# A change to a kernel

A Trainium2 kernel in raw Bass. Each change is traced through the code before it is run; then its result is given, and at the end why.

## The inputs

From the reference program:

~~~python
D_MODEL = 2048
BATCH = 1
SEQ = 256
DEPTH = 2
N_A_LAYERS = DEPTH // 2
N_B_LAYERS = DEPTH - N_A_LAYERS
SSM_WIDTH = D_MODEL // 2
SSM_GROUP = 16
SSM_GROUPS = SSM_WIDTH // SSM_GROUP
SSM_STATE = 64
DT_MIN = 0.001
DT_MAX = 0.1
N_HEADS = 16
HEAD_DIM = 128
N_KV_HEADS = 4
HEADS_PER_KV = N_HEADS // N_KV_HEADS
ATTN_WIDTH = N_HEADS * HEAD_DIM
KV_WIDTH = N_KV_HEADS * HEAD_DIM
N_BRANCH = 3
CMP_BLOCK = 32
CMP_STRIDE = 16
SEL_BLOCK = 64
N_SELECT = 16
WINDOW = 512
Q_BLOCK = 64
B_IN_WIDTH = ATTN_WIDTH * (1 + N_BRANCH) + N_BRANCH * N_HEADS
LN_EPS = 1e-5
DEEPNORM_ALPHA = (2 * DEPTH) ** 0.25
DEEPNORM_BETA = (8 * DEPTH) ** -0.25
MASK_VALUE = -1e30
FORCE_SCORE = 1e6
DEPTH_2 = 1
DIFF_WIDTH = D_MODEL // 2
SB_WIDTH = D_MODEL - DIFF_WIDTH
DIFF_QK_DIM = 64
DIFF_V_DIM = 2 * DIFF_QK_DIM
DIFF_HEADS = DIFF_WIDTH // DIFF_V_DIM
SB_HEAD_DIM = 128
SB_HEADS = SB_WIDTH // SB_HEAD_DIM
D_FF = 4 * D_MODEL
ROPE_THETA = 500000.0
ROPE_FRACTION_DEN = 4
BLOCK_Q = 128
def setup_inputs(seed=0):
    out = dict(first_inputs(seed))
    for name, value in second_inputs(seed + 1).items():
        if name != "x":
            out[name + "_2"] = value
    return out
def setup_inputs(seed=0):
    import zlib
    import numpy as np
    out = dict(_drawn_inputs(seed))
    spreads = {}
    factors = {'a_lam_re': 64.0,
     'a_b_re': 3.596,
     'a_b_im': 3.661,
     'a_c_re': 3.674,
     'a_c_im': 3.496,
     'a_b_glu': 38.178,
     'cmp_pos_k': 61.542,
     'cmp_pos_v': 8.0,
     'lambda_q1_2': 8.0,
     'lambda_k1_2': 8.0}
    for name, (base, spread) in spreads.items():
        noise = np.random.default_rng([zlib.crc32(name.encode()), seed]).standard_normal(out[name].shape)
        drawn = base * np.exp(spread * noise) if base else spread * noise
        out[name] = jnp.asarray(drawn.astype(out[name].dtype))
    for name, factor in factors.items():
        out[name] = (out[name] * factor).astype(out[name].dtype)
    return out
~~~

## The kernel

This version passes the check below. Parts that the changes do not touch are left out, as marked.

~~~python
import math
import numpy as np
import concourse.bass as bass
from concourse import mybir
F32 = mybir.dt.float32
F32R = mybir.dt.float32r
ALU = mybir.AluOpType
ACT = mybir.ActivationFunctionType
AX_X = mybir.AxisListType.X
P = 128
TOK = 256
NT = TOK // P
# ... lines 13 to 20 left out
NST = 32
PH, NB = 4, TOK // 4
QST = NST // 4
# ... lines 24 to 52 left out
ROTARY_AT = [(1, 6), (1, 7), (2, 1), (2, 3), (7, 3), (7, 7), (8, 3), (8, 5)]
# ... lines 54 to 62 left out
    def wait(self, value=None):
# ... lines 64 to 67 left out
_CONST = {}
# ... lines 69 to 75 left out
def constants():
    c = np.zeros((P, CONST_W), np.float32)
    def put(name, value):
        at, width = _CONST[name]
        c[:, at:at + width] = value.reshape(P, width)
# ... lines 81 to 103 left out
def build(nc, ins, out):
# ... lines 105 to 108 left out
    def at(name, shape, dt, offset):
        return nc.alloc_sbuf_tensor_at(name, shape, dt, offset=offset)
# ... lines 111 to 113 left out
    RAW = at("raw", [P, SLOTS, 2, COLS], F32, base)
    WHL = at("w_high_low", [P, 2, SPLIT, 2, COLS], F32R, base + 32 * K1)
    WH, WL = (WHL[:, part, :, :, :] for part in range(2))
    XX = at("x_high_low", [P, KT, 2, TOK], F32R, base + 64 * K1)
    XH, XL = (XX[:, :, part, :] for part in range(2))
    X = at("x_rows", [P, NT, DM], F32, base + 96 * K1)
    HH = at("h_high", [P, KT, TOK], F32R, base + 112 * K1)
    HL = at("h_low", [P, KT, TOK], F32R, base + 128 * K1)
    placed = {}
    def region(start, limit):
        place = [start]
        def take(name, shape, dt=F32):
            size = int(np.prod(shape[1:])) * 4
            t = at(name, shape, dt, base + place[0])
            placed[name] = base + place[0]
# ... lines 129 to 132 left out
    END = 207 * K1 + 500
# ... lines 134 to 143 left out
    STATS = at("ln_stats", [P, NT, 4, 6], F32, placed["param_rows"])
    CS = at("chunk_squares", [P, NT, 4], F32, placed["param_rows"] + 256)
    MV = small("mean_var", [P, NT, 2])
    LDT = at("log_dt_rows", [P, 2], F32, placed["mean_var"])
    RSTD = small("rstd", [P, 8])
    MHALF = small("minus_half", [P, 8])
    TINY = small("tiny", [P, 2])
    MS = small("mean_squares", [P, 8])
    HNC = small("head_gains", [P, 2])
    ssm = region(157 * K1, END)
    UT = ssm("u_cols", [P, CB, PH, NB])
    YT = ssm("y_cols", [P, CB, TOK])
    ZT = ssm("z_cols", [P, CB, TOK])
# ... lines 157 to 169 stand in the diff
    CXC = at("c_powers_compact", [P, 3, 2, QST, 16], F32, placed["z_cols"])
    BASE = at("rotation_base", [P, 2, NST, 16], F32, placed["transposed_tmp"])
    XF = [at("x_cols0", [P, KT // 2, TOK], F32, placed["u_cols"]), at("x_cols1", [P, KT // 2, TOK], F32, base + 112 * K1)]
    CX = [at(f"c_powers{i}", [P, PH, 2, QST, 2, 16], F32, base + (96 + 8 * i) * K1) for i in range(2)]
    GL = at("g_low", [P, CB, TOK], F32R, base + 96 * K1)
    core = region(112 * K1, 144 * K1)
    BT = core("b_rows", [P, QST, 2, P])
    BU = core("block_inputs", [P, 2, QST, NB])
    T1 = core("products_a", [P, 2, QST * NB])
    T2 = core("products_b", [P, 2, QST * NB])
    BB = core("b_powers", [P, 2, QST, PH, 2, 16])
    CC = core("c_compact", [P, 2, NST, 16])
# ... lines 182 to 191 left out
    KVC = at("kv_cmp", [P, 2, 2, CSTRIDE, TOK // CSTRIDE, 2, KVH], F32R, base + 112 * K1)
# ... lines 193 to 209 left out
    GT = at("gate_cols", [P, TOK], F32, placed["probs"])
    GW = at("gate_w", [P, KT, GATES], F32, base + kv_end)
    GWS = [at("gate_w_high", [P, KT, GATES], F32R, base + kv_end + 3 * K1),
           at("gate_w_low", [P, KT, GATES], F32R, base + kv_end + 6 * K1)]
    HN = at("normed_rows", [P, NT, DM], F32, base + 173 * K1)
    GB2 = at("gain_bias", [P, 2, DM], F32, base + 181 * K1)
    SQR = at("row_squares_out", [P, COLS], F32, base + 203 * K1)
# ... lines 217 to 226 left out
    SA, SB, SC = (at(f"stick_{x}", [P, 2, 384], F32, placed[y]) for x, y in zip("abc", ("probs_first", "probs_second", "mixed_cols")))
# ... lines 228 to 233 left out
    RD = at("root_diagonals", [P, NT, P], F32, placed["rotary_tmp"])
    LAM4 = at("lambda_rows", [P, 4, 64], F32, base + 206 * K1)
    LSM = at("lambda_small", [P, 8], F32, base + 207 * K1)
# ... lines 237 to 243 left out
    PAIRS = ACC + BANKS
# ... lines 245 to 247 left out
    slot_used = sem("slot_used")
    acc_free = sem("acc_free")
    act_part = sem("act_part")
# ... lines 251 to 267 left out
    zeroed = sem("zeroed")
    glu_bias = sem("glu_bias")
    ring_full, ring_read = sem("ring_full"), sem("ring_read")
    bb_ready, cx_first, cx_ready = sem("bb_ready"), sem("cx_first"), sem("cx_ready")
    bb_spread, cx_spread = sem("bb_spread"), sem("cx_spread")
    diag_ready, decay_ready = sem("diag_ready"), sem("decay_ready")
    inputs_read, scanned = sem("inputs_read"), sem("scanned")
# ... lines 275 to 315 left out
    def bu_fill(q, ri):
        return q_fill(q + 1) - 3 + ri
# ... lines 318 to 321 left out
    def _(sp):
# ... lines 323 to 341 left out
        for s in range(SLOTS):
            slot(U_AIN, s, rows_cols(A_IN, 2 * P * s, 0))
            if s in (1, 3, 4):
                x_piece(1 + (1, 3, 4).index(s))
# ... lines 346 to 391 left out
        for n in range(12):
            half, kind = divmod(n, 6)
# ... lines 394 to 407 left out
    def _(pe):
# ... lines 409 to 450 left out
        def tile_turn(first, n, rows=0):
            t, b = divmod(n, 4)
            if t:
                pe.wait_ge(tr_tmp, first + PORTIONS.index((0, 4 * b, 4)) + 1)
# ... lines 455 to 468 left out
        def transposes(first, rows, ready=None, i0=0, i1=8):
# ... lines 470 to 506 left out
        def c_turn(n):
# ... lines 508 to 512 left out
            for ri in range(2):
                for cb in range(4):
                    for w in range(2):
                        pick = ID.rearrange("p (s w c) -> p s w c", w=2, c=16)[:, :, w, :]
                        o = bank[64 * w:64 * w + 64, (4 * ri + cb) * 64:(4 * ri + cb + 1) * 64].rearrange("p (s c) -> p s c", c=16)
                        ins_ = nc.tensor.matmul(o, CN[:, ri, 4 * n + cb, :], pick, start=True, stop=True)
# ... lines 519 to 527 left out
        def u_turn():
            bank = ring(u_fill())
            pe.wait_ge(acc_free, 1)
            for st in range(QST):
                s4 = st % 4
                for k in range(PH):
                    ins_ = nc.tensor.matmul(bank[32 * k:32 * k + 32, st * NB:(st + 1) * NB], ID[:, 32 * s4:32 * s4 + 32],
                                            UT[:, st // 4, PH - 1 - k, :], start=True, stop=True)
            ins_.then_inc(ring_full, 1)
        def bu(q):
# ... lines 538 to 542 left out
            for ri in range(2):
                bank = ring(bu_fill(q, ri))
                for st in range(QST):
                    ins_ = nc.tensor.matmul(bank[:, st * NB:(st + 1) * NB], BT[:, st, ri, :], UP[q % 2][:, st, :],
                                            start=True, stop=True)
                ins_.then_inc(ring_full, 1)
        def taps(q):
            pe.wait_ge(cx_first, q + 1)
            pe.wait_ge(cx_spread, q + 1)
            bank = ring(tap_fill(q))
            for cb in range(2):
                for s4 in range(4):
                    st = 4 * cb + s4
                    for ri in range(2):
                        cols = BB[:, ri, st, 0, :, :].rearrange("p w c -> p (w c)")
                        o = bank[32 * s4:32 * s4 + 32, 96 * cb:96 * cb + 96].rearrange("p (d c) -> p d c", d=3)
# ... lines 559 to 564 stand in the diff
            y_ = BK[3].rearrange("p (b t) -> p b t", b=2)
            for cb in range(2):
                nc.tensor.matmul(y_[:, cb, :], DG[:, cb, :], UT[:, 2 * q + cb, :, :].rearrange("p i n -> p (i n)"),
                                 start=cb == 0, stop=False, skip_group_check=True)
            pe.wait_ge(ring_read, tap_fill(q) + 1)
            for cb in range(2):
                for d in range(3):
                    ins_ = nc.tensor.matmul(y_[:, cb, d * NB:3 * NB], KD[:, cb, d, :],
                                            UT[:, 2 * q + cb, 0:3 - d, :].rearrange("p i n -> p (i n)"),
                                            start=False, stop=False, skip_group_check=True)
            ins_.then_inc(taps_done, 1)
        def y(q):
            pe.wait_ge(hs_ready, q + 1)
            y_ = BK[3].rearrange("p (b t) -> p b t", b=2)
            for cb in range(2):
                for i in range(PH):
                    for ri in range(2):
                        for s4 in range(4):
                            st = 4 * cb + s4
                            late = i < PH - 1
                            ins_ = nc.tensor.matmul(y_[32 * s4:32 * s4 + 32, cb, i * NB + late:(i + 1) * NB],
                                                    CX[q % 2][:, i + 1 if late else 0, ri, st, :, :].rearrange("p w c -> p (w c)"),
                                                    H[:, ri, st, 0:NB - late], start=False, stop=ri == 1, skip_group_check=True)
            ins_.then_inc(y_full, 1)
        def beside(tau):
            if tau == 0:
                x_turn(1)
                params_turn(1)
            if tau == 2:
                x_turn(2)
            if tau == 3:
                x_turn(3)
            if tau == 7:
                c_turn(0)
                c_turn(1)
            if tau == 9:
                b_turn(0)
                u_turn()
            if tau == 10:
# ... lines 604 to 609 stand in the diff
                bu(1)
            if tau == 17:
                y(0)
            if tau == 18:
                taps(1)
            if tau == 21:
                b_turn(2)
            if tau == 22:
                bu(2)
            if tau == 23:
                y(1)
            if tau == 24:
                taps(2)
            if tau == 27:
                b_turn(3)
            if tau == 28:
                bu(3)
            if tau == 29:
# ... lines 628 to 633 stand in the diff
            beside(s)
        pe.wait_ge(split_done, TR_X + 8)
        for au in range(1, 4):
            gemm(U_AIN + au, G_AIN + au, "cols", extras=lambda s, au=au: beside(SLOTS * au + s))
        for n, (c, k) in enumerate(GLU_ORDER):
            if k == 0:
                pe.wait_ge(acc_free, G_GLU + c - 1)
            pe.wait_ge(h_ready, k + 1)
            tick(SLOTS * U_GLU + n, n, "cols", (G_GLU + c) % 2, 2 * k, k == 0, k == 3, HH, GL)
            if n == 2:
                y(3)
        for c in range(3):
# ... lines 646 to 661 left out
        for kv_ in range(2):
            for s4 in range(4):
                s = 4 * kv_ + s4
                pe.wait_ge(lo_ready, (U_KV + 3) * SLOTS + s + 1)
                for i8 in range(8):
                    i = 8 * s4 + i8
                    half, i16 = divmod(i, CSTRIDE)
# ... lines 669 to 798 left out
        def diff_scores(n):
            h = n % 4
            if h == 0:
                pe.wait_ge(acc_free, G_QKV + 6 * (n // 4) + 3)
                pe.wait_ge(rot_done, 4 * (n // 4) + 4)
                pe.wait_ge(zeroed, 7)
# ... lines 805 to 881 left out
        for n in range(12):
            j, kind = divmod(n, 6)
# ... lines 884 to 918 left out
        def wide(unit, free, pairs, ready=None, extras=None):
            for s in range(SLOTS):
# ... lines 921 to 924 left out
                for m in range(4):
                    if s == 0 and m % 2 == 0:
                        pe.wait_ge(acc_free, free[m // 2])
                    both = PAIRS[pairs[m // 2]][:, m % 2, :]
                    for j in range(2):
                        nc.tensor.matmul(both, WH[:, k, j, m * P:(m + 1) * P], XX[:, 2 * s + j, :, :].rearrange("p c t -> p (c t)"),
                                         start=s == 0 and j == 0, stop=False, skip_group_check=True)
                    for j in range(2):
                        ins_ = nc.tensor.matmul(both[:, 0:TOK], WL[:, k, j, m * P:(m + 1) * P], XH[:, 2 * s + j, :],
# ... lines 934 to 956 left out
    def _(act):
# ... lines 958 to 1007 left out
        def c_copy(n):
            bank = filled(C_FILL + n)
            for ri in range(2):
                ins_ = nc.scalar.activation(CC[:, ri, 16 * n:16 * n + 16, :].rearrange("p s c -> p (s c)"),
                                            bank[:, 256 * ri:256 * ri + 256], ACT.Copy, scale=-1.0 if ri else 1.0)
            ins_.then_inc(ring_read, 1)
        def c_spread(q):
            act.wait_ge(ring_read, C_FILL + q // 2 + 1)
            if q < 2:
                act.wait_ge(zeroed, 5)
# ... lines 1018 to 1023 left out
        def b_spread(q):
# ... lines 1025 to 1027 left out
            else:
                act.wait_ge(zeroed, 1)
# ... lines 1030 to 1034 left out
        def c_powers_spread(q):
            act.wait_ge(cx_ready, q + 1)
            for w in range(2):
                h = slice(64 * w, 64 * w + 64)
                ins_ = nc.scalar.activation(CX[q % 2][h, 1:4, :, :, w, :].rearrange("p k r s c -> p (k r s) c"),
                                            CXC[h, :, :, :, :].rearrange("p k r s c -> p (k r s) c"), ACT.Copy)
            ins_.then_inc(cx_spread, 1)
# ... lines 1042 to 1050 left out
        def bu_copy(q):
            if q:
                act.wait_ge(inputs_read, q)
            for ri in range(2):
                bank = filled(bu_fill(q, ri))
                nc.scalar.activation(BU[:, ri, :, :].rearrange("p s n -> p (s n)"), bank[:, :], ACT.Copy).then_inc(ring_read, 1)
        def taps_copy(q):
            bank = filled(tap_fill(q))
            if q:
                act.wait_ge(taps_done, q)
            else:
                act.wait_ge(zeroed, 2)
            for s4 in range(4):
                h = slice(32 * s4, 32 * s4 + 32)
                dst = KD.rearrange("p b d c -> p (b d) c")[h, :, 32 * s4:32 * s4 + 32]
                ins_ = nc.scalar.activation(dst, bank[h, 0:192].rearrange("p (a c) -> p a c", c=32), ACT.Copy)
            ins_.then_inc(ring_read, 1)
        def diagonals(q):
            if q:
                act.wait_ge(taps_done, q)
            for cb in range(2):
# ... lines 1072 to 1080 stand in the diff
            if au == 0:
                act.wait_ge(split_done, TR_X + 8)
            for b in range(2):
                ins_ = nc.scalar.activation(UT[:, 4 * au + 2 * b:4 * au + 2 * b + 2, :, :].rearrange("p m i n -> p (m i n)"),
                                            ACC[au][:, b, :], ACT.Copy)
            ins_.then_inc(acc_free, 1)
        def z_epilogue(zu):
            for b in range(2):
                if b == 0:
                    done(SLOTS * (zu + 3))
                nc.scalar.activation(ZT[:, 4 * zu + 2 * b:4 * zu + 2 * b + 2, :].rearrange("p m t -> p (m t)"),
                                     ACC[zu][:, b, :], ACT.Tanh, scale=0.5).then_inc(act_part, 1)
# ... lines 1093 to 1095 left out
        def beside(tau):
            if tau == 0:
                params_copy(1, 1)
                act.wait_ge(params_done, 1)
                nc.scalar.activation(SP[:, 0, :], PT[:, 1, 64:96], ACT.Exp).then_inc(tab_act, 1)
# ... lines 1101 to 1103 left out
            if tau == 1:
                act.wait_ge(tab_dve, 1)
                nc.scalar.activation(SP[:, 1, :], SP[:, 3, :], ACT.Exp)
                nc.scalar.activation(SP[:, 6, :], SP[:, 3, :], ACT.Exp, scale=float(PH)).then_inc(tab_act, 1)
            if tau == 2:
                act.wait_ge(tab_dve, 2)
                nc.scalar.activation(SP[:, 4:6, :], SP[:, 4:6, :], ACT.Sin, scale=SINK).then_inc(tab_act, 1)
                rounded(2, 4)
                x_cols(4, 6)
            if tau == 3:
                x_cols(6, 8)
                rounded(4, 6)
            if tau == 4:
                rounded(6, 8)
            if tau == 6:
                act.wait_ge(params_done, 2)
                diagonals(0)
# ... lines 1121 to 1127 stand in the diff
            if tau == 7:
                c_copy(0)
                c_copy(1)
                c_spread(0)
                c_spread(1)
            if tau == 8:
                u_copy(0)
                b_spread(0)
            if tau == 9:
                b_copy(0)
                u_turned()
            if tau == 10:
                c_powers_spread(0)
                bu_copy(0)
            if tau == 11:
                taps_copy(0)
                diagonals(1)
            if tau == 13:
                b_spread(1)
            if tau == 15:
                b_copy(1)
# ... lines 1149 to 1159 stand in the diff
            if tau == 19:
                b_spread(2)
            if tau == 21:
# ... lines 1163 to 1173 stand in the diff
            if tau == 25:
                b_spread(3)
            if tau == 27:
# ... lines 1177 to 1188 stand in the diff
                high(0)
            beside(tau)
        z_epilogue(1)
        assert seen[0] == 4 * SLOTS + LEAD, seen[0]
        high(0, 2)
        gelu(3)
        high(0, 3)
        for c in range(2):
            if c:
                high(0, 2)
            done(SLOTS * U_GLU + (6, 8)[c])
            for m in range(4):
# ... lines 1201 to 1228 left out
        def kvc_high(n):
            for k in range(4):
                b, half = divmod(k, 2)
# ... lines 1232 to 1238 left out
        unit(first=lambda: kvc_high(0))
        unit(first=lambda: kvc_high(1))
        unit(first=lambda: half_copy(U_KV + 2, G_KV + 2, flat(KS[:, 0:2, :])))
# ... lines 1242 to 1252 left out
        unit(first=comp_rows, extras=comp_hidden)
        unit(first=lambda: half_copy(U_KV + 4, G_KV + 3, VS[:, 0, :]))
        unit(first=lambda: half_copy(U_KV + 5, G_KV + 4, flat(KW[:, 0:2, :])))
        unit(first=lambda: half_copy(U_KV + 6, G_KV + 5, VW[:, 0, :]))
# ... lines 1257 to 1326 left out
        def row_square(i):
            t, c = divmod(i, 4)
# ... lines 1329 to 1344 left out
        def qkv_epilogue(n):
            j, kind = divmod(n, 6)
# ... lines 1347 to 1408 left out
        for n in range(12):
            j, kind = divmod(n, 6)
# ... lines 1411 to 1487 left out
    def _(v):
        steps = Steps(v, dve_steps)
        seen = [SLOTS]
        V = nc.vector
        def low(base_, n=1):
            for _ in range(n):
# ... lines 1494 to 1497 left out
                V.tensor_tensor(WL[:, k, :, :], RAW[:, p % SLOTS, :, :], WH[:, k, :, :].bitcast(F32), ALU.subtract).then_inc(
# ... lines 1499 to 1517 left out
        def split(high, low_, src, sem_=None):
# ... lines 1519 to 1521 left out
            V.tensor_tensor(low_, src, f32(high), ALU.subtract).then_inc(sem_ or split_done, 1)
        def rounding_left(i0, i1):
            for i in range(i0, i1):
                v.wait_ge(xh_ready, i + 1)
                V.tensor_tensor(XL[:, 2 * i:2 * i + 2, :], XF[i // 4][:, 2 * i % 8:2 * i % 8 + 2, :],
                                f32(XH[:, 2 * i:2 * i + 2, :]), ALU.subtract).then_inc(split_done, 1)
        def split_turned(first, i0=0, i1=8):
# ... lines 1529 to 1532 left out
        V.tensor_copy(PR[64:96, 1, :].rearrange("s (w p) -> s w p", w=2), LDT[64:96, :].unsqueeze(2).to_broadcast([32, 2, 64])).then_inc(rows_set, 1)
        TT = lambda o, a, b, op: steps.link(V.tensor_tensor(o, a, b, op))
        TS = lambda o, a, s1, s2, o1, o2: steps.link(V.tensor_scalar(o, a, s1, s2, o1, o2))
        dt, mag, theta, red, w2_ = (SP[:, i, :] for i in (0, 1, 2, 8, 9))
        lr, li = PT[:, 1, 0:32], PT[:, 1, 32:64]
        r_, rh, rl = SP[:, 10, :], SP[:, 12, :], SP[:, 14, :]
        cr, ci, inv, t0, t1, less = (SP[:, i, :] for i in (8, 9, 11, 13, 15, 7))
        def angles():
            v.wait_ge(tab_act, 1)
            V.tensor_tensor(SP[:, 3, :], lr, dt, ALU.mult).then_inc(tab_dve, 1)
            TT(theta, li, dt, ALU.mult)
# ... lines 1544 to 1551 left out
            TT(rl, r_, rh, ALU.subtract)
        def turns(whole, high, low_, sin_, cos_):
            TS(sin_, whole, MAGIC, -MAGIC, ALU.add, ALU.add)
            TT(sin_, high, sin_, ALU.subtract)
            TT(sin_, sin_, low_, ALU.add)
            TS(cos_, whole, 0.25, MAGIC, ALU.add, ALU.add)
            TS(cos_, cos_, -MAGIC, -0.25, ALU.add, ALU.add)
            TT(cos_, high, cos_, ALU.subtract)
            TT(cos_, cos_, low_, ALU.add)
            TS(cos_, cos_, 0.5, -0.5, ALU.min, ALU.max)
            V.tensor_scalar(sin_, sin_, 0.5, -0.5, ALU.min, ALU.max).then_inc(tab_dve, 1)
        def base_products():
            wide = [P, NST, 16]
            for o, f in ((BASE[:, 0, :, :], r_), (T1[:, 0, :].rearrange("p (s a) -> p s a", a=16), rh),
                         (T1[:, 1, :].rearrange("p (s a) -> p s a", a=16), rl)):
                TT(o, f.unsqueeze(2).to_broadcast(wide), const("steps").unsqueeze(1).to_broadcast(wide), ALU.mult)
        def base_turns():
            turns(BASE[:, 0, :, :], T1[:, 0, :].rearrange("p (s a) -> p s a", a=16), T1[:, 1, :].rearrange("p (s a) -> p s a", a=16),
                  BASE[:, 1, :, :], BASE[:, 0, :, :])
        def factors():
            TT(t0, lr, lr, ALU.mult)
            TT(t1, li, li, ALU.mult)
            TT(t0, t0, t1, ALU.add)
            steps.link(V.reciprocal(inv, t0))
            v.wait_ge(tab_act, 3)
            TT(AK[:, 1, 0, :], SP[:, 5, :], mag, ALU.mult)
            TT(AK[:, 1, 1, :], SP[:, 4, :], mag, ALU.mult)
            ar, ai = AK[:, 1, 0, :], AK[:, 1, 1, :]
            TS(less, ar, -1.0, None, ALU.add, ALU.bypass)
            TT(t0, less, lr, ALU.mult)
            TT(t1, ai, li, ALU.mult)
            TT(t0, t0, t1, ALU.add)
            TT(COEF[:, 0, 0, :], t0, inv, ALU.mult)
            TT(t0, ai, lr, ALU.mult)
            TT(t1, less, li, ALU.mult)
            TT(t0, t0, t1, ALU.subtract)
            TT(COEF[:, 0, 1, :], t0, inv, ALU.mult)
        def complex_times(out, a, b, n):
            wide = [P, n, 2, NST]
            steps.inc(V.tensor_tensor(PW[:, 0, 0:n, :, :], a, b[:, 0, :].unsqueeze(1).unsqueeze(1).to_broadcast(wide), ALU.mult))
            TT(PW[:, 1, 0:n, :, :], a, b[:, 1, :].unsqueeze(1).unsqueeze(1).to_broadcast(wide), ALU.mult)
            steps.inc(V.tensor_tensor(out[:, :, 0, :], PW[:, 0, 0:n, 0, :], PW[:, 1, 0:n, 1, :], ALU.subtract))
            TT(out[:, :, 1, :], PW[:, 0, 0:n, 1, :], PW[:, 1, 0:n, 0, :], ALU.add)
# ... lines 1595 to 1598 left out
        def b_powers(q, ri):
            st = slice(8 * q, 8 * q + 8)
            wide = [P, PH, QST, 16]
            if ri == 0:
# ... lines 1603 to 1606 left out
            f = [COEF[:, :, i, st].unsqueeze(3).to_broadcast(wide) for i in range(2)]
            b = [BN[:, i, st, :].unsqueeze(1).to_broadcast(wide) for i in range(2)]
            m = [T2[:, i, :].rearrange("p (k s c) -> p k s c", k=PH, c=16) for i in range(2)]
            steps.inc(V.tensor_tensor(m[0], f[0], b[ri], ALU.mult))
            TT(m[1], f[1], b[1 - ri], ALU.mult)
            ins_ = V.tensor_tensor(BBC[:, ri, :, :, :].rearrange("p s k c -> p k s c"), m[0], m[1], ALU.add if ri else ALU.subtract)
            if ri:
# ... lines 1614 to 1617 left out
        def c_powers(q, ri):
            st = slice(8 * q, 8 * q + 8)
            wide = [P, 3, QST, 16]
            if ri == 0:
                v.wait_ge(ring_read, C_FILL + q // 2 + 1)
                if q:
                    v.wait_ge(cx_spread, q)
            a = [AK[:, 1:4, i, st].unsqueeze(3).to_broadcast(wide) for i in range(2)]
            c = [CC[:, i, st, :].unsqueeze(1).to_broadcast(wide) for i in range(2)]
            m = [T2[:, i, 0:384].rearrange("p (k s c) -> p k s c", k=3, c=16) for i in range(2)]
            steps.inc(V.tensor_tensor(m[0], a[0], c[ri], ALU.mult))
            TT(m[1], a[1], c[1 - ri], ALU.mult)
            ins_ = V.tensor_tensor(CXC[:, :, ri, :, :], m[0], m[1], ALU.subtract if ri else ALU.add)
            if ri:
                ins_.then_inc(cx_ready, 1)
                v.wait_ge(cx_ready, q + 1)
            else:
                steps.link(ins_)
        def rotations(q, i):
            wide = [P, QST, 8, 8]
            st = slice(8 * q, 8 * q + 8)
            if q == 0 and i == 0:
                v.wait_ge(tab_act, 4)
            coarse = [BASE[:, j, st, 8:16].unsqueeze(3).to_broadcast(wide) for j in range(2)]
            fine = [BASE[:, j, st, 0:8].unsqueeze(2).to_broadcast(wide) for j in range(2)]
# ... lines 1643 to 1655 stand in the diff
            if i == 1:
                V.tensor_tensor(T2[:, :, :], sin_, wide2(BU)[:, ::-1, :], ALU.mult).then_inc(inputs_read, 1)
            if i == 2:
                steps.wait()
                v.wait_ge(inputs_read, q + 1)
                steps.inc(V.tensor_tensor(T1[:, 0, :], T1[:, 0, :], T2[:, 0, :], ALU.add))
                steps.link(V.tensor_tensor(T1[:, 1, :], T1[:, 1, :], T2[:, 1, :], ALU.subtract))
# ... lines 1663 to 1675 stand in the diff
                steps.inc(V.tensor_tensor(T1[:, :, :], cos_, T2[:, :, :], ALU.mult))
            if i == 1:
                if q:
                    v.wait_ge(y_full, q)
                steps.inc(V.tensor_tensor(wide2(H), sin_, T2[:, ::-1, :], ALU.mult))
            if i == 2:
                steps.wait()
                steps.inc(V.tensor_tensor(wide2(H)[:, 0, :], T1[:, 0, :], wide2(H)[:, 0, :], ALU.subtract))
                V.tensor_tensor(wide2(H)[:, 1, :], T1[:, 1, :], wide2(H)[:, 1, :], ALU.add).then_inc(hs_ready, 1)
                v.wait_ge(hs_ready, q + 1)
        def inputs(q):
            for i in range(3):
# ... lines 1688 to 1691 left out
        def states_end(q):
            turn_states(q, 1)
            turn_states(q, 2)
        def z_epilogue(zu):
            for b in range(2):
                part()
                zt = flat(ZT[:, 4 * zu + 2 * b:4 * zu + 2 * b + 2, :])
                ins_ = V.scalar_tensor_tensor(zt, zt, 1.0, ACC[zu][:, b, :], ALU.add, ALU.mult)
                if b:
                    ins_.then_inc(acc_free, 1)
                else:
                    steps.inc(ins_)
        def y_split(q):
            v.wait_ge(gelu_done, q + 1)
            if q < 3:
                v.wait_ge(y_full, 3)
            split(HH[:, 2 * q:2 * q + 2, :], GL[:, 2 * q:2 * q + 2, :], YT[:, 2 * q:2 * q + 2, :], h_ready)
        def beside(tau):
            if tau == 0:
                angles()
            if tau == 1:
                turns(r_, rh, rl, SP[:, 4, :], SP[:, 5, :])
# ... lines 1714 to 1721 left out
                factors()
                rounding_left(4, 8)
            if tau == 5:
                powers()
            if tau == 6:
                b_powers(0, 0)
            if tau == 7:
                b_powers(0, 1)
            if tau == 8:
                c_powers(0, 0)
                c_powers(0, 1)
            if tau == 9:
# ... lines 1734 to 1761 stand in the diff
            if tau == 13:
                v.wait_ge(params_done, 2)
                V.tensor_scalar(PT[:, 0, 72:80], PT[:, 0, 72:80], 0.5, None, ALU.mult, ALU.bypass).then_inc(glu_bias, 1)
                v.wait_ge(const_rest, 16)
                steps.inc(V.tensor_copy(ID_R[:, :], const("ident")))
        for tau in range(4 * SLOTS):
            if tau + LEAD >= seen[0]:
                low(0)
# ... lines 1770 to 1776 stand in the diff
        y_split(3)
        low(0, 3)
        for k in range(0, 8, 2):
            g_, z_ = flat(YT[:, k:k + 2, :]), flat(ZT[:, k:k + 2, :])
            steps.inc(V.scalar_tensor_tensor(g_, g_, 0.25, z_, ALU.mult, ALU.mult))
        steps.wait()
        for c in range(2):
            for b in range(2):
                part()
                part()
                g_ = flat(YT[:, 4 * c + 2 * b:4 * c + 2 * b + 2, :])
                ins_ = V.scalar_tensor_tensor(g_, ACC[c][:, b, :], 1.0, g_, ALU.add, ALU.mult)
# ... lines 1789 to 1830 left out
        def tile_normed(t, c):
            xr = X[:, t, c * COLS:(c + 1) * COLS]
            V.tensor_scalar(xr, xr, MV[:, t, 0:1], RSTD[:, t:t + 1], ALU.subtract, ALU.mult).then_inc(tile_rows, 1)
# ... lines 1834 to 1877 left out
        def kvc_add(n):
            pos = (PT[:, 0, 80:112], PT[:, 1, 96:128])[n]
            v.wait_ge(slot_used, SLOTS * (U_KV + n + 1))
            for k in range(4):
                b, half = divmod(k, 2)
                shift = pos[:, CSTRIDE * half:CSTRIDE * (half + 1)].unsqueeze(1).unsqueeze(1).to_broadcast([P, 2, TOK // CSTRIDE, CSTRIDE])
                V.tensor_tensor(kv_pieces(KVS[:, 4 * n + k, :]), kv_pieces(ACC[(G_KV + n) % 2][:, b, :]), shift,
                                ALU.add).then_inc(kv_added if k < 3 else acc_free, 1)
        def kvc_low(n, k):
            b, half = divmod(k, 2)
# ... lines 1888 to 1893 left out
            ins_ = V.tensor_tensor(lo_, kv_pieces(KVS[:, 4 * n + k, :]), f32(hi_), ALU.subtract)
# ... lines 1895 to 1901 left out
        unit(first=lambda: kvc_add(0), extras=kvc_lows(0))
        unit(first=lambda: kvc_add(1), extras=kvc_lows(1))
        unit(first=lambda: half_copy(U_KV + 2, G_KV + 2, flat(KS[:, 2:4, :])))
        unit()
        unit(first=lambda: half_copy(U_KV + 4, G_KV + 3, VS[:, 1, :]))
# ... lines 1907 to 1912 left out
        unit(first=lambda: half_copy(U_KV + 5, G_KV + 4, flat(KW[:, 2:4, :])))
# ... lines 1914 to 1916 left out
        V.tensor_tensor(GWS[1][:, :, :], GW[:, :, :], f32(GWS[0][:, :, :]), ALU.subtract).then_inc(gate_split, 1)
        unit(first=lambda: half_copy(U_KV + 6, G_KV + 5, VW[:, 1, :]))
# ... lines 1919 to 1936 left out
        def group(g, more, base_):
            def maxima(n):
                v.wait_ge(s_full, g * 10 + (n + 1))
                if n < 2:
                    c = CP[:, n, :, :]
                    bias = const("cmp_bias")[:, 16 * n:16 * n + 16].unsqueeze(1).to_broadcast([P, 4, 16])
                    steps.link(V.tensor_tensor(c, BK[n][:, 0:64].rearrange("p (h n) -> p h n", h=4), bias, ALU.add))
                    steps.link(V.tensor_reduce(NM[:, n, 0:4], c, AX_X, ALU.max))
                    V.tensor_tensor(c, c, NM[:, n, 0:4].unsqueeze(2).to_broadcast([P, 4, 16]), ALU.subtract).then_inc(nm_ready, 1)
# ... lines 1946 to 1977 left out
            def z_epilogue(j):
                v.wait_ge(o_read, g * 10 + (2, 6, 10)[j])
                for t in range(NT):
                    v.wait_ge(z_tanh, g * 6 + (2 * j + t + 1))
                    z_ = ZB[:, t, :]
                    ins_ = V.scalar_tensor_tensor(z_, z_, 1.0, ACC[(1 + j) % 2][:, t, :], ALU.add, ALU.mult)
                    if t:
                        ins_.then_inc(acc_free, 1)
                        v.wait_ge(acc_free, g * 4 + (G_NSA + 2 + j))
                    else:
                        steps.link(ins_)
                if j == 0:
                    V.tensor_tensor(YB[:, :, :], ZB[:, :, :], OB[:, 0, :, :], ALU.mult).then_inc(z_used, 1)
                    return
                steps.link(V.tensor_tensor(ZB[:, :, :], ZB[:, :, :], OB[:, j, :, :], ALU.mult))
                v.wait_ge(z_used, g * 3 + j)
                ins_ = V.tensor_tensor(YB[:, :, :], YB[:, :, :], ZB[:, :, :], ALU.add)
                ins_.then_inc(z_used, 1)
                if j == 2:
                    v.wait_ge(z_used, g * 3 + 3)
                    V.tensor_copy(TINY[:, 0:1], TINY[:, 1:2]).then_inc(rows_ready, 1)
            for j in range(3 + more):
                def beside(s, j=j):
# ... lines 2001 to 2007 left out
                    if i == 12:
                        z_epilogue(0)
                unit(base_, first=(lambda j=j: z_epilogue(j - 1)) if j > 1 else None, extras=beside)
            if more:
                q_epilogue(g, g + (parts[0] + 1))
            else:
                z_epilogue(2)
# ... lines 2015 to 2041 left out
        def natural(i):
            t, c = divmod(i, 4)
# ... lines 2044 to 2073 left out
        def lambdas():
            v.wait_ge(lam_act, 1)
            steps.link(V.tensor_tensor(LSM[:, 2:3], LSM[:, 1:2], LSM[:, 0:1], ALU.subtract))
# ... lines 2077 to 2079 left out
        def rotary(n, b):
            d = (DQ, KR)[n % 2][:, 2 * b:2 * b + 2, :]
            wide = [P, 2, TOK]
            v.wait_ge(rot_raw, 2 * n + b + 1)
            steps.link(V.stream_shuffle(flat(RT[:, :, :]), flat(d), PARTNER))
            steps.inc(V.tensor_tensor(RT[:, :, :], RT[:, :, :], const("sin").unsqueeze(1).to_broadcast(wide), ALU.mult))
            steps.link(V.tensor_tensor(d, d, const("cos").unsqueeze(1).to_broadcast(wide), ALU.mult))
            if n % 2:
                for m in range(2):
                    half = slice(64 * m, 64 * m + 64)
                    ins_ = V.tensor_tensor(DK[half, m, 2 * b:2 * b + 2, :], d[half, :, :], RT[half, :, :], ALU.add)
                    if m == 0:
                        steps.inc(ins_)
            else:
                ins_ = V.tensor_tensor(d, d, RT[:, :, :], ALU.add)
            ins_.then_inc(rot_done, 1)
            v.wait_ge(rot_done, 2 * n + b + 1)
# ... lines 2097 to 2099 left out
        def qkv_epilogue(n):
            j, kind = divmod(n, 6)
# ... lines 2102 to 2109 left out
            for b in range(2):
                dst = (SQ if kind == 3 else SK)[:, 2 * b:2 * b + 2, :]
                ins_ = V.scalar_tensor_tensor(dst, ACC[(G_QKV + n) % 2][:, b, :].rearrange("p (m t) -> p m t", m=2),
                                              HD ** -0.5 if kind == 3 else 1.0, RR[:, :].unsqueeze(1).to_broadcast([P, 2, TOK]),
# ... lines 2114 to 2136 left out
        def second_stage(kind, j, i):
            for h in range(4):
# ... lines 2139 to 2170 left out
                else:
                    if j and i == 4 * h + 8:
                        mean_square(order)
                    if i == 4 * h:
# ... lines 2175 to 2178 left out
                        V.scalar_tensor_tensor(a, b, 2.0, s_, ALU.mult, ALU.subtract).then_inc(sb_abs, 1)
                        if j and h >= 2:
                            normed(order - 2)
                    if i == 4 * h + 1:
                        a, b, c = SA[:, r, :], SB[:, r, :], SC[:, r, :]
                        v.wait_ge(sb_act, 3 * n + 2)
                        steps.link(V.tensor_tensor(b, b, a, ALU.subtract))
                        steps.link(V.tensor_tensor(c, b, BK[0][:, 0:384], ALU.subtract))
                        V.tensor_tensor(diagonal(c), diagonal(c), const("strict").unsqueeze(1).to_broadcast([P, 2, P]),
# ... lines 2188 to 2198 left out
        for n in range(12):
            j, kind = divmod(n, 6)
            def beside(s, n=n, j=j, kind=kind):
                if n < 2 and NATURAL[8 * n + s] is not None:
                    natural(NATURAL[8 * n + s])
                if n == 1:
                    if s == 3:
                        root()
                    if s == 4:
                        root_diagonals()
                    if s == 5:
                        rotary_tables()
                if n == 2 and s == 0:
                    lambda_sums()
                if n == 2 and s == 4:
# ... lines 2214 to 2225 stand in the diff
            if n == 0:
                qkv_epilogue(11)
            for i in (2 * n, 2 * n + 1):
                second_stage("sb", 1, i)
        def gained_left(chunk):
            for i in (2 * chunk, 2 * chunk + 1):
                v.wait_ge(tr_tmp, TR_H2 + i + 1)
                for j in range(2):
                    kt = 2 * i + j
                    ins_ = V.scalar_tensor_tensor(XL[:, kt, :], BK[i % 4][:, j * TOK:(j + 1) * TOK], PT[:, 0, 48 + kt:49 + kt],
                                                  f32(XH[:, kt, :]), ALU.mult, ALU.subtract)
                ins_.then_inc(split_done, 1)
# ... lines 2238 to 2258 left out
        def hidden(q, j):
            for b in range(2):
                v.wait_ge(hid_part, q * 8 + (2 * j + b + 1))
                both = PAIRS[b if j % 2 == 0 else 2 + b].rearrange("p m (c t) -> p m c t", c=2)
                sum_ = SUM[:, b, :].rearrange("p (m t) -> p m t", m=2)
                ins_ = V.tensor_tensor(sum_, sum_, both[:, :, 0, :], ALU.add)
# ... lines 2265 to 2277 left out
            for b in range(2):
                kt = 4 * j + 2 * b
                v.wait_ge(hid_high, q * 8 + (2 * j + b + 1))
                V.tensor_tensor(flat(HL[:, kt:kt + 2, :]), HID[:, b, :], f32(flat(HH[:, kt:kt + 2, :])), ALU.subtract).then_inc(h_ready, 1)
# ... lines 2282 to 2330 left out
    def _(pool):
        GP = nc.gpsimd
        steps = Steps(pool, pool_steps)
        GP.memset(PR[:, 0, :], 0.0).then_inc(pool_steps, 1)
        pool.wait_ge(pool_steps, 1)
        tiles = lambda w: w.rearrange("(k p) -> k p", p=P)
        rows = [(PR[0:16, 0, :], tiles(ins["ln_g"][0])), (PR[16:32, 0, :], tiles(ins["ln_b"][0])),
                (PR[32:48, 0, :], tiles(ins["ln1_2"][0])), (PR[48:64, 0, :], tiles(ins["ln2_2"][0])),
                (PR[64:72, 0, :], tiles(ins["a_d"][0])), (PR[72:80, 0, :], tiles(ins["a_b_glu"][0])),
                (PR[80:112, 0, :], ins["cmp_pos_k"])]
        assert len(rows) == PARAM_DMAS
        for dst, src in rows:
            pool.dma_start(dst, src).then_inc(params_in, 16)
        for i, name in enumerate(("diff_head_norm_2", "sb_head_norm_2")):
# ... lines 2345 to 2351 stand in the diff
        def rsqrt(n, t0=0, t1=NT):
            pool.wait_ge(ms_rows, n)
            GP.tensor_tensor(RSTD[:, t0:t1], MS[:, t0:t1], MHALF[:, t0:t1], ALU.pow).then_inc(rstd_rows, 1)
        def gains(dst, name, layer, cols):
            src = ins[name][layer] if layer is not None else ins[name]
            return dst, src[cols].partition_broadcast(P)
        pool.wait_ge(h_ready, 8)
        pool.wait_ge(y_full, 4)
        for i, name in enumerate(("cmp_w2_k", "cmp_w2_v")):
            pool.dma_start(W2[:, i, :], ins[name]).then_inc(kvp_in, 16)
        for half in range(2):
# ... lines 2363 to 2374 left out
            for n in range(4):
# ... lines 2376 to 2378 left out
                steps.link(GP.tensor_tensor(xr, xr, GB[:, 0, part_], ALU.mult))
                pool.wait_ge(slot_used, U_KV * SLOTS + 5 + 16 * half + 4 * n)
                ins_ = GP.tensor_tensor(xr, xr, GB[:, 1, part_], ALU.add)
# ... lines 2382 to 2393 left out
        for m in range(2):
            GP.memset(DK[64 - 64 * m:128 - 64 * m, m, :, :], 0.0).then_inc(zeroed, 1)
            pool.wait_ge(zeroed, 6 + m)
# ... lines 2397 to 2401 left out
        def head_rsqrt(order):
            pool.wait_ge(ms_dve, order + 1)
            r = order % 2
            GP.tensor_tensor(SM[:, r, 20:22], SM[:, r, 18:20], MHALF[:, 0:2], ALU.pow).then_inc(r_pool, 1)
        def second_stage(kind, j, i):
            for h in range(4):
# ... lines 2408 to 2412 left out
                else:
                    if j and i == 4 * h + 8:
                        head_rsqrt(order)
                    if i == 4 * h + 5:
                        pool.wait_ge(sb_act, 3 * n + 3)
                        d = SA[:, n % 2, :].rearrange("p (b q) -> p b q", b=3)[:, 0:3:2, :]
                        GP.tensor_tensor(d, d, const("strict").unsqueeze(1).to_broadcast([P, 2, P]), ALU.mult).then_inc(f_pool, 1)
# ... lines 2420 to 2449 left out
~~~

## The check

Each version is built for the chip and then run in the instruction-level simulator with its race detector on. The run must end, and the outputs must be finite and agree with the reference within bounds. A version can fail by a data race, a semaphore race, a deadlock, NaN or inf, wrong values, a read of memory that it has not written, or a refusal by the build. The simulator fills memory that was never written with NaN and refuses most reads of bytes that still belong to an earlier tile.

## Change 1, to the kernel above

~~~diff
--- before.py
+++ after.py
@@ -157,13 +157,16 @@
     BN = ssm("b_natural", [P, 2, NST, 16])
     RO = ssm("rotations", [P, 2, QST, NB])
     H = ssm("states", [P, 2, QST, NB])
-    DECAY = ssm("decay", [P, 2, QST, NB])
+    DECAY = ssm("decay", [P, QST, NB])
+    RO_SIN = ssm("rotations_sin1", [P, QST, NB])
     KD = ssm("tap_blocks", [P, 2, 3, P])
     DG = ssm("skip_diagonals", [P, 2, P])
     SP = ssm("ssm_params", [P, 16, NST])
     AK = ssm("a_powers", [P, 4, 2, NST])
     COEF = ssm("b_factors", [P, 4, 2, NST])
-    PW = ssm("power_tmp", [P, 2, 3, 2, NST])
+    RO_COS = ssm("rotations_cos1", [P, QST, NB])
+    PW = at("power_tmp", [P, 2, 3, 2, NST], F32, placed["rotations_cos1"])
+    ROT = [(RO[:, 0, :, :], RO[:, 1, :, :]), (RO_COS[:, :, :], RO_SIN[:, :, :])]
     CN = at("c_natural", [P, 2, CB, 64], F32, placed["y_cols"])
     UP = [at(f"u_phases{i}", [P, QST, NB], F32, placed["y_cols"] + (4 + 2 * i) * K1) for i in range(2)]
     BBC = at("b_powers_compact", [P, 2, QST, PH, 16], F32, placed["z_cols"] + 4 * K1)
@@ -559,6 +562,7 @@
                         ins_ = nc.tensor.matmul(o, cols, CX[q % 2][:, 0:3, ri, st, :, :].rearrange("p d w c -> p d (w c)"),
                                                 start=ri == 0, stop=ri == 1)
             ins_.then_inc(ring_full, 1)
+        def inside(q):
             pe.wait_ge(diag_ready, q + 1)
             if q:
                 pe.wait_ge(gelu_done, q)
@@ -604,6 +608,8 @@
                 bu(0)
             if tau == 11:
                 taps(0)
+            if tau in (12, 19, 25):
+                inside((12, 19, 25).index(tau))
             if tau == 15:
                 b_turn(1)
             if tau == 16:
@@ -628,6 +634,7 @@
                 y(2)
             if tau == 30:
                 taps(3)
+                inside(3)
         params_turn(0)
         for s in range(SLOTS):
             whole_tick(s)
@@ -1072,9 +1079,9 @@
                 ins_ = nc.scalar.activation(DG[:, cb, :], ID, ACT.Copy, scale=PT[:, 0, 64 + 2 * q + cb:65 + 2 * q + cb])
             ins_.then_inc(diag_ready, 1)
         def decay(q):
-            if q >= 2:
-                act.wait_ge(scanned, q - 1)
-            nc.scalar.activation(DECAY[:, q % 2, :, 1:NB], SP[:, 6, 8 * q:8 * q + 8].unsqueeze(2).to_broadcast([P, QST, NB - 1]),
+            if q:
+                act.wait_ge(scanned, q)
+            nc.scalar.activation(DECAY[:, :, 1:NB], SP[:, 6, 8 * q:8 * q + 8].unsqueeze(2).to_broadcast([P, QST, NB - 1]),
                                  ACT.Copy).then_inc(decay_ready, 1)
         def u_copy(au):
             done(SLOTS * (au + 1))
@@ -1121,7 +1128,6 @@
                 act.wait_ge(zeroed, 3)
                 act.wait_ge(tab_act, 2)
                 decay(0)
-                decay(1)
             if tau == 5:
                 act.wait_ge(tab_dve, 3)
                 nc.scalar.activation(BASE[:, :, :, :], BASE[:, :, :, :], ACT.Sin, scale=SINK).then_inc(tab_act, 1)
@@ -1149,11 +1155,11 @@
             if tau == 16:
                 u_copy(1)
                 bu_copy(1)
+                c_powers_spread(1)
             if tau == 17:
-                c_powers_spread(1)
                 gelu(0)
                 c_spread(2)
-                decay(2)
+                decay(1)
             if tau == 18:
                 taps_copy(1)
                 diagonals(2)
@@ -1163,11 +1169,11 @@
                 b_copy(2)
             if tau == 22:
                 bu_copy(2)
+                c_powers_spread(2)
             if tau == 23:
-                c_powers_spread(2)
                 gelu(1)
                 c_spread(3)
-                decay(3)
+                decay(2)
             if tau == 24:
                 taps_copy(2)
                 diagonals(3)
@@ -1177,12 +1183,14 @@
                 b_copy(3)
             if tau == 28:
                 bu_copy(3)
+                decay(3)
+                c_powers_spread(3)
             if tau == 29:
-                c_powers_spread(3)
+                act.wait_ge(cx_spread, 4)
+                z_epilogue(0)
                 gelu(2)
             if tau == 30:
                 taps_copy(3)
-                z_epilogue(0)
         for tau in range(4 * SLOTS):
             p = tau + LEAD
             if p >= seen[0]:
@@ -1643,13 +1651,13 @@
             m = [T2[:, j, :].rearrange("p (s a b) -> p s a b", a=8, b=8) for j in range(2)]
             steps.inc(V.tensor_tensor(m[0], coarse[0], fine[i], ALU.mult))
             TT(m[1], coarse[1], fine[1 - i], ALU.mult)
-            TT(RO[:, i, :, :].rearrange("p s (a b) -> p s a b", a=8), m[0], m[1], ALU.add if i else ALU.subtract)
-        both = [P, 2, QST * NB]
-        cos_ = RO[:, 0, :, :].rearrange("p s n -> p (s n)").unsqueeze(1).to_broadcast(both)
-        sin_ = RO[:, 1, :, :].rearrange("p s n -> p (s n)").unsqueeze(1).to_broadcast(both)
+            TT(ROT[q % 2][i].rearrange("p s (a b) -> p s a b", a=8), m[0], m[1], ALU.add if i else ALU.subtract)
+        def turning(q):
+            return [x.rearrange("p s n -> p (s n)").unsqueeze(1).to_broadcast([P, 2, QST * NB]) for x in ROT[q % 2]]
         def wide2(x):
             return x.rearrange("p r s n -> p r (s n)")
         def turn_inputs(q, i):
+            cos_, sin_ = turning(q)
             if i == 0:
                 v.wait_ge(ring_read, bu_fill(q, 1) + 1)
                 steps.inc(V.tensor_tensor(T1[:, :, :], cos_, wide2(BU), ALU.mult))
@@ -1663,13 +1671,14 @@
         def scan(q):
             v.wait_ge(decay_ready, q + 1)
             for ri in range(2):
-                ins_ = V.tensor_tensor_scan(T2[:, ri, :], DECAY[:, q % 2, :, :].rearrange("p s n -> p (s n)"), T1[:, ri, :],
+                ins_ = V.tensor_tensor_scan(T2[:, ri, :], DECAY[:, :, :].rearrange("p s n -> p (s n)"), T1[:, ri, :],
                                             0.0, ALU.mult, ALU.add)
                 if ri:
                     ins_.then_inc(scanned, 1)
                 else:
                     steps.inc(ins_)
         def turn_states(q, i):
+            cos_, sin_ = turning(q)
             if i == 0:
                 steps.wait()
                 v.wait_ge(scanned, q + 1)
@@ -1734,28 +1743,29 @@
                 rotations(0, 0)
             if tau == 10:
                 rotations(0, 1)
-            if tau == 31:
+            if tau == 30:
                 z_epilogue(0)
-                y_split(1)
+            if tau in (11, 16, 22):
+                rotations((11, 16, 22).index(tau) + 1, 0)
+            if tau in (11, 17, 23):
+                rotations((11, 17, 23).index(tau) + 1, 1)
             for q in range(4):
-                first = 12 + 6 * q
-                if tau == first - 2 and q:
-                    c_powers(q, 0)
-                    c_powers(q, 1)
-                if tau == first - 1 and q:
-                    rotations(q, 0)
-                    rotations(q, 1)
+                first = 12 + 6 * q - (q == 3)
                 if tau == first:
                     if q < 3:
                         b_powers(q + 1, 0)
                         b_powers(q + 1, 1)
                     inputs(q)
-                if tau == first + 2 or (q == 3 and tau == first + 1):
+                if tau == first + 1 and q < 3:
+                    c_powers(q + 1, 0)
+                    c_powers(q + 1, 1)
+                if tau == first + 2 - (q == 3):
                     states(q)
-                if tau == first + 3:
+                if tau == first + 3 - (q == 3):
                     states_end(q)
-            if tau == 30:
+            if tau == 31:
                 y_split(0)
+                y_split(1)
             if tau == 6:
                 steps.inc(V.memset(MHALF[:, :], -0.5))
                 steps.inc(V.memset(TINY[:, :], 0.0))
@@ -1770,7 +1780,6 @@
             beside(tau)
         assert seen[0] == 4 * SLOTS + LEAD, seen[0]
         y_split(2)
-        states_end(3)
         low(0)
         z_epilogue(1)
         low(0)
@@ -2214,12 +2223,12 @@
                     lambdas()
                 if s == 1 and kind in (1, 2):
                     raw_copied(2 * j + kind - 1)
-                if (n, s) in ROTARY_AT:
-                    rotary(*divmod(ROTARY_AT.index((n, s)), 2))
                 if kind >= 3:
                     second_stage("diff", j, 8 * (kind - 3) + s)
                 elif j:
                     second_stage("sb", j - 1, 8 * kind + s)
+                if (n, s) in ROTARY_AT:
+                    rotary(*divmod(ROTARY_AT.index((n, s)), 2))
             unit(first=(lambda n=n: qkv_epilogue(n - 1)) if n else None, extras=beside, ticks=SLOTS if n else SLOTS - 3)
         for n in range(12):
             low(0)
@@ -2345,7 +2354,7 @@
             pool.dma_start(HNC[:, i:i + 1], ins[name][0].rearrange("(p o) -> p o", o=1)).then_inc(hn_in, 16)
         GP.memset(BB[:, :, :, :, :, :], 0.0).then_inc(zeroed, 1)
         GP.memset(KD[:, :, :, :], 0.0).then_inc(zeroed, 1)
-        GP.memset(DECAY[:, :, :, 0:1], 0.0).then_inc(zeroed, 1)
+        GP.memset(DECAY[:, :, 0:1], 0.0).then_inc(zeroed, 1)
         pool.wait_ge(tr_full, TR_X + 8)
         for i in range(2):
             GP.memset(CX[i][:, :, :, :, :, :], 0.0).then_inc(zeroed, 1)
~~~

### Trace

1. Hunks in order.
   - Allocation: DECAY halves to [P,QST,NB]. RO_SIN and RO_COS are added, PW moves onto RO_COS, and ROT pairs the rotation tables by q parity.
   - PE: `taps` splits and its second half becomes `inside(q)` at tau 12, 19, 25 and 30. It touches BK[3], KD, DG, UT and taps_done.
   - ACT: `decay(q)` waits `scanned` for every q>0 and moves to tau 17, 23 and 28. `c_powers_spread` moves to 16, 22 and 28. `z_epilogue(0)` moves to 29 behind a wait on cx_spread 4.
   - Vector: rotations write ROT[q%2] at 11, 16/17 and 22/23. c_powers(q+1) sits at first+1. The q=3 chain starts at 29 and states_end(3) enters the loop. z_epilogue(0) is at 30, y_split(0) and (1) at 31.
   - Vector later: `rotary` follows `second_stage`.
   - Pool: the DECAY memset loses an index.

2. Space. The `ssm` region starts at 157 KiB. UT, YT and ZT take 8 KiB each, reaching 181. BN, RO and H take 4 each, reaching 193. DECAY and RO_SIN take 2 each, reaching 197. KD takes 3, DG 1, SP 2, AK 1 and COEF 1, reaching 205. RO_COS takes 2048 bytes and ends at exactly 207 KiB = 211968. `END = 207 * K1 + 500` is 212468, so 500 bytes remain. PW needs 2·3·2·32·4 = 1536 bytes and fits inside RO_COS.

3. Does PW collide with the rotation table? PW is written and read by `complex_times`, called for `powers()` at tau 5. RO_COS is first written by rotations(1,0) at tau 11, on the same Vector queue. The last op of `complex_times` is a linked TT, so its readers have finished. LAM4 at 206 KiB overlaps RO_COS's upper half. Its load and gate are left out, so nothing is concluded from them. LSM at 207 KiB starts past the end.

4. ROT lifetimes.
   - ROT[0] serves q=0: inputs at 12, states at 14, states_end at 15. rotations(2,·) overwrite it at 16 and 17. `turn_states(0,2)` opens with `steps.wait()` and ends with `v.wait_ge(hs_ready, q + 1)`, so the sine reader is finished.
   - ROT[1] serves q=1 until states_end at 21 and is rewritten at 22 and 23. q=2 reads ROT[0] from 24 to 27.
   - q=3 has first=29: inputs 29, states 30, states_end 31, reading ROT[1].
   - Each `turning(q)` takes the matching pair, shape [P,2,512] after broadcast, as before.

5. T2 is shared by rotations, b_powers, c_powers, inputs and the scan. Could c_powers(1) at 13 destroy live data? inputs(0) at 12 finishes with T1 += T2, whose final op is linked, so T2 is dead. c_powers(1) ends by waiting cx_ready 2. The scan at 14 then writes T2 from T1, which c_powers does not touch. Rotations at 16/17 and 22/23 fall after states_end. Within tau 11 all TTs are linked. For q=3 no c_powers intervenes.

6. Single DECAY. decay(0) waits zeroed 3 and writes columns 1 to 63, Pool having zeroed column 0. decay(1) at ACT 17 waits scanned 1, raised by scan(0) at Vector 14. scan(1) at Vector 20 waits decay_ready 2. decay(2) at 23 needs scan(1). decay(3) at 28 needs scan(2) at Vector 26, and scan(3) at 30 needs decay_ready 4. The chain alternates with no cycle.

7. CX and CXC.
   - c_powers(1,2,3) run at Vector 13, 19 and 25, waiting cx_spread 1, 2 and 3 from ACT 10, 16 and 22. The spreads at 16, 22 and 28 wait cx_ready 2, 3 and 4 from Vector 13, 19 and 25.
   - Does spread(2) overwrite CX[0] while y(0) reads it? But c_powers_spread(2) at ACT 22 still follows gelu(0) at 17, which consumes y(0)'s bank; gelu's wait line is left out. Likewise spread(3) at 28 follows gelu(1) at 23. Both relations existed before the move.

8. ZT over CXC. CXC occupies bytes 0 to 3071 of z_cols. ACT `z_epilogue(0)` writes ZT[0:4], the first 4096 bytes. Does the earlier tanh tear the copy still reading CXC? `act.wait_ge(cx_spread, 4)` waits for spread(3)'s completion, which itself followed c_powers(3). BBC lies at +4 KiB, outside this half. The accumulator needs only `done(24)`. Vector's z_epilogue(0) at 30 takes act_part from ACT 29, and ACT 29 precedes its own wait for y(2).

9. The `inside` split. taps(0) fills its ring bank at PE 11, ACT 11 copies it, and inside(0) at PE 12 waits that ring_read and diag_ready 1. Ring fills keep their order, since `inside` takes no ring bank. BK[3] is still guarded by gelu_done q: 1 from ACT 17 for inside(1) at 19, 2 from 23 for inside(2) at 25, 3 from 29 for inside(3) at 30.

10. Can ACT and PE now block each other? diagonals(1) at ACT 11 waits taps_done 1, which comes only after PE tick 12. Tick 12 needs its high half from ACT. ACT's loop uses `p = tau + LEAD` and calls `high` before `beside`, so at tau 11 halves through 11+LEAD are issued. Any LEAD of at least 1 covers tick 12. Its definition is left out, but the tail `assert seen[0] == 4 * SLOTS + LEAD` treats it as a lead. The same spacing holds for ACT 18 with PE 19 and ACT 24 with PE 25. Vector at those times waits on nothing later from ACT: c_powers(2) at 19 needs ACT 16.

11. The end of the loop.
   - inputs(3) at 29 needs bu_copy(3) at ACT 28, whose inputs_read 3 came at Vector 24. H for q=3 waits y_full 3, from PE 29.
   - y_split(0) and (1) write HH over BT and GL over CX[0]. `v.wait_ge(y_full, 3)` covers bu(3) at PE 28, because MATMULs complete in order as the Trainium skill's TensorE page states, and it covers y(2), CX[0]'s last reader.
   - y(3) uses CX[1] and waits hs_ready 4, now raised earlier.

12. Rotary order. At n=7, s=3, second_stage("sb",0,11) now precedes rotary(2,0). Rotary keeps its rot_raw wait and its links. The rot_done wait printed in diff_scores sits at h=0 and asks for 4·(n//4)+4. No printed line makes the sb stage depend on rotary, so the swap only shortens a block.

13. Weighing: no printed line gives a fault. The riskiest new access is the tanh write of ZT over CXC, closed by `act.wait_ge(cx_spread, 4)`. Next is DECAY's single copy, closed by `act.wait_ge(scanned, q)`. What remains rests on LEAD and on LAM4's unseen load. The forecast is that the version passes.

Verdict before the run: it passes the check (chance of passing: 86 in 100).

### Result

The version passed the check. It also gave the right result on a Trainium2 chip.

## Why change 1 passed

A near version failed with a data race:

~~~text
RaceCondition: Single-core race (core 0)
WRITE(z_cols_71) without proper synchronization with prior op READ(c_powers_compact_88) which is Activation instruction #141, but this WRITE is only synchronized with Activation instructions through #136.
Prior Instruction I-14774 : ACT Activation wait:S[cx_ready]>=4 out=[dt.float32@c_powers1_93_set+512:[[2048, 64], [32, 48], [1, 16]]] in=[dt.float32@c_powers_compact_88_set:[[768, 64], [1, 768]], 0, 1, 0] func=ActivationFunctionType.Copy 
[cut]
~~~

From that version to this one:

~~~diff
--- before.py
+++ after.py
@@ -1186,6 +1186,7 @@
                 decay(3)
                 c_powers_spread(3)
+            if tau == 29:
+                act.wait_ge(cx_spread, 4)
                 z_epilogue(0)
-            if tau == 29:
                 gelu(2)
             if tau == 30:
~~~

The place closest to breaking is `z_epilogue(0)` on ACT. Its Tanh writes `ZT[:, 0:4]`, the first 4096 bytes of `z_cols`. `CXC` is placed on the first 3072 of those, and `c_powers_spread(3)` reads it on the same engine shortly before.

`act.wait_ge(cx_spread, 4)` holds the Tanh back until the last copy of that spread has completed.

The near version lacks this wait and calls `z_epilogue(0)` directly after `c_powers_spread(3)`. Its message names the pair: a WRITE of `z_cols_71` against READ(`c_powers_compact_88`), Activation instruction #141, with the write synchronized only through #136. The read carries `S[cx_ready]>=4`, so it belongs to spread 3; likely it is the `w=0` copy.

The rule comes from the message: order on one ACT queue does not count as synchronization for a write over bytes that an earlier instruction reads. The Trainium skill's ScalarE page fits it, since back-to-back ACTIVATEs overlap by about 93 ns. Whether the near version would corrupt data on a chip is not run.

In the kernel before the change, `z_epilogue(0)` followed `taps_copy(3)`. That copy waits for the bank of `taps(3)`, and `taps` waits `cx_spread, q + 1`, so spread 3 was already covered.

The trace in hindsight. Step 8 decided it: it found the overlap and the line that closes it, and its 3071, 4096 and 24 recount correctly.

Step 5's "T1 += T2" is false for one half: `T1[:, 1, :]` uses `ALU.subtract`. T2 is dead afterwards either way. Step 12's "only shortens a block" goes too far: no timing is printed, and at (7, 3), (7, 7) and (8, 3) the swap also delays rotary behind `second_stage`.

Steps 3 (LAM4's load, `powers`, `Steps`), 7 and 9 (`gelu`) and 10 (LEAD) rested on left-out lines. The pass removes the deadlock doubt of step 10 and the race doubts of steps 3, 7 and 9 under the checker. The right result on the chip is one observation for the chip.

To carry over. When an ACT write is moved earlier over a buffer that shares bytes with an ACT copy's source, look for the semaphore wait that covers that copy's completion. Check whether the old place had it only indirectly, through another engine's wait.
